# A change to a kernel

A Trainium2 kernel in raw Bass. Each change is traced through the code before it is run; then its result is given, and at the end why.

## The inputs

From the reference program:

~~~python
D_MODEL = 1024
BATCH = 1
SEQ = 256
DEPTH = 2
N_NSA_HEADS = 8
N_NSA_KV = 2
NSA_GROUP = N_NSA_HEADS // N_NSA_KV
N_SB_HEADS = 4
N_FOX_HEADS = 4
HEAD_DIM = D_MODEL // (N_NSA_HEADS + N_SB_HEADS + N_FOX_HEADS)
MIX_WIDTH = (N_NSA_HEADS + N_SB_HEADS + N_FOX_HEADS) * HEAD_DIM
ROPE_DIM = HEAD_DIM // 4
ROPE_THETA = 500000.0
CMP_BLOCK = 32
CMP_STRIDE = 16
CMP_HIDDEN = HEAD_DIM
SEL_BLOCK = 64
SEL_TOPK = 16
WINDOW = 512
Q_BLOCK = 128
SEL_Q_BLOCK = 32
MEM_LEN = 256
N_MEM_HEADS = 4
MEM_HEAD_DIM = 64
D_FF = 2816
CONV_WIDTH = 3
EPS = 1e-6
NSA_Q = N_NSA_HEADS * HEAD_DIM
NSA_KV = N_NSA_KV * HEAD_DIM
NSA_GATES = 3 * N_NSA_HEADS
SB_W = N_SB_HEADS * HEAD_DIM
FOX_W = N_FOX_HEADS * HEAD_DIM
IN_COLS = NSA_Q + 6 * NSA_KV + NSA_GATES + 3 * SB_W + 3 * FOX_W + N_FOX_HEADS
GRID_W = 64
CTX_LEN = 256
N_MIXERS = 2
RET_HEADS = 4
RET_QK_DIM = D_MODEL // RET_HEADS
RET_V_DIM = 2 * D_MODEL // RET_HEADS
RET_CHUNK = 128
DECAY_EXP_FWD = 5.0
DECAY_EXP_BWD = 5.5
def setup_inputs(seed=0):
    out = dict(first_inputs(seed))
    for name, value in second_inputs(seed + 1).items():
        if name != "x":
            out[name + "_2"] = value
    return out
def setup_inputs(seed=0):
    import zlib
    import numpy as np
    out = dict(_drawn_inputs(seed))
    spreads = {}
    factors = {'norm_mix': 3.144,
     'b_forget': 3.522,
     'cmp_pe_k': 8.0,
     'norm_cross': 8.0,
     'norm_mem': 8.0,
     'conv_b': 4.748,
     'norm_mix_2': 3.9,
     'norm_ffn_2': 6.535,
     'final_norm_2': 2.715}
    for name, (base, spread) in spreads.items():
        noise = np.random.default_rng([zlib.crc32(name.encode()), seed]).standard_normal(out[name].shape)
        drawn = base * np.exp(spread * noise) if base else spread * noise
        out[name] = __import__('jax').numpy.asarray(drawn.astype(out[name].dtype))
    for name, factor in factors.items():
        out[name] = (out[name] * factor).astype(out[name].dtype)
    return out
~~~

## The kernel

This version passes the check below. Parts that the changes do not touch are left out, as marked.

~~~python
import numpy as np
from contextlib import ExitStack
import concourse.bass as bass
from concourse import mybir
S = 256
D = 1024
KB = D // 128
DEPTH = 2
DH = 64
D_FF = 2816
FB = D_FF // 128
NC_BLK = 16
# ... lines 13 to 20 left out
RET_HEADS = 4
FIRST = [("q", 8, 2), ("kv", 14, 2), ("mkv", 4, 0), ("out", 8, 1), ("mq", 2, 0), ("mo", 2, 0),
# ... lines 23 to 30 left out
        table.append(dict(name=name, layer=i, n=n, ada=ada, steps=n // 2, r0=r, p0=p, per=2 + ada))
# ... lines 32 to 34 left out
TABLE, N_STREAM = stage_table()
def next_piece(st, i, s):
    return i * st["per"] + (st["r0"] + 2 + s * (st["per"] // 2))
def piece_place(st, i, s):
    if type(i) is int and i == 0:
        return st["r0"] + s
    return i * st["per"] + (st["r0"] + 2 - st["per"] + s * (st["per"] // 2))
# ... lines 42 to 109 left out
    for half, pos in enumerate((t // 64, t % 64)):
# ... lines 111 to 128 left out
        self.eng, self.sem, self.n, self.i, self.per = eng, sem, 0, None, 0
# ... lines 130 to 136 left out
        self.i, self.per, self.n_in = i, per, self.n
# ... lines 138 to 140 left out
def transformer(nc, xT_d, memT_d, ctxT_d, stream_d, vecs_d, const_d, rope1_d, rope2_d, decay_d,
# ... lines 142 to 145 left out
    with ctx:
        def sb(name, shape, dt=F32):
            return ctx.enter_context(nc.sbuf_tensor(name, shape, dt))
        def sem(name):
            return ctx.enter_context(nc.semaphore(name))
# ... lines 151 to 154 left out
        AH = sb("AH", [128, KB, 2, S], F32R)
# ... lines 156 to 192 left out
        mod = sb("mod", [128, DEPTH, 48])
# ... lines 194 to 198 left out
        def at(name, shape, kb, dt=F32):
# ... lines 200 to 218 left out
        acc = [ctx.enter_context(nc.psum_tensor(f"acc{i}", [128, 512], F32)) for i in range(4)]
        proj = [ctx.enter_context(nc.psum_tensor(f"proj{i}", [128, 512], F32)) for i in range(2)]
        ob = [ctx.enter_context(nc.psum_tensor(f"ob{i}", [128, 512], F32)) for i in range(2)]
# ... lines 222 to 230 left out
        consumed = sem("consumed")
        wh_ready = sem("wh_ready")
        mm_done = sem("mm_done")
        bank_free = [sem("bank_free0"), sem("bank_free1")]
        sq_ready, sq_used, rms_ready = sem("sq_ready"), sem("sq_used"), sem("rms_ready")
        t_ready, nh_ready, nl_ready = sem("t_ready"), sem("nh_ready"), sem("nl_ready")
        x_ready = sem("x_ready")
        a_chain, v_chain, p_chain = sem("a_chain"), sem("v_chain"), sem("p_chain")
        setup_a, setup_v, setup_p = sem("setup_a"), sem("setup_v"), sem("setup_p")
        gwh_ready, gwl_ready, gate_mm, gates_ready, fa_ready, fl_ready, fw_ready, cc_mm, cc_ready = (
            sem(n) for n in ("gwh_ready", "gwl_ready", "gate_mm", "gates_ready", "fa_ready", "fl_ready", "fw_ready", "cc_mm", "cc_ready"))
        rope_mm, cos_done, rope_done = sem("rope_mm"), sem("cos_done"), sem("rope_done")
        turn_mm, turned = sem("turn_mm"), sem("turned")
        kb_ready, hid_mm, hid_ready, cmp_mm, kc_ready, vc_ready = (
            sem(n) for n in ("kb_ready", "hid_mm", "hid_ready", "cmp_mm", "kc_ready", "vc_ready"))
        cs_mm, cs_ready, ce_ready, pc_ready, pct_mm, pct_ready = (
            sem(n) for n in ("cs_mm", "cs_ready", "ce_ready", "pc_ready", "pct_mm", "pct_ready"))
        sc_ready, max_ready, exp_ready, p_ready, t_mm, pt_ready, pv_done = (
            sem(n) for n in ("sc_ready", "max_ready", "exp_ready", "p_ready", "t_mm", "pt_ready", "pv_done"))
        ln_ready, sp_ready, cut_ready = (sem(n) for n in ("ln_ready", "sp_ready", "cut_ready"))
        oh_ready, ol_ready = sem("oh_ready"), sem("ol_ready")
        tap_ready, silu_ready, prod_ready, fh_ready, fl2_ready = (
            sem(n) for n in ("tap_ready", "silu_ready", "prod_ready", "fh_ready", "fl2_ready"))
        ada_ready, mod_mm, mod_ready, ret_sc, ret_w, ret_o, ret_sq, ret_ms, ret_rms, ret_t, ret_h, ret_l = (
# ... lines 255 to 260 stand in the diff
            for j in range(4):
                for g in range(2):
                    for branch in (1, 2):
                        out.append(dict(kind="soft", b=j, g=g, q=P[64 * g:64 * g + 64, j, :],
                                        k=P[64 * g:64 * g + 64, 8 + branch, :], v=2 * (branch - 1),
                                        gate=(g * 4 + j) * 3 + branch, first=False))
            for b, kind, q, k, v in ((6, "fox", 6, 13, 8), (4, "stick", 4, 11, 4)):
# ... lines 268 to 287 left out
        def loop(eng, steps, step, chain=None, per=0, peel=False):
# ... lines 289 to 299 left out
        def _(sp):
# ... lines 301 to 308 left out
            def ask(r, turn, s):
                sp.wait_ge(consumed, r - (RING - 1))
# ... lines 311 to 313 left out
                sp.sem_inc(loaded, 1)
# ... lines 315 to 320 left out
            for r in range(N_STREAM - LAG, N_STREAM):
                sp.wait_ge(arrived[r % RING], 16 * (r // RING + 1))
                sp.sem_inc(loaded, 1)
# ... lines 324 to 328 left out
        def _(act):
            A = nc.scalar.activation
            chain = Chain(act, a_chain)
            n = dict(norm=0, split=0, x=0, q=0, u=0, soft=0, stick=0, o=0, tap=0, pair=0, ret=0)
# ... lines 333 to 342 stand in the diff
                        if not last:
                            split(next_piece(st, i, s), s)
                        elif k + 1 < len(TABLE):
                            split(TABLE[k + 1]["r0"] + s, s)
                        if evac:
                            evac(i, s)
                loop(act, st["steps"], step, chain, per, peel)
                if evac:
                    n["q"] += st["steps"]
            def upper(step, count):
                act.wait_ge(prod_ready, count)
                A(FH[:, step, :], prod[:], ACT.Copy).then_inc(fh_ready, 1)
            def copy_to(dst, scale=1.0):
                def evac(i, s):
                    A(dst(i * 2 + s), proj[s][:, 0:S], ACT.Copy, scale=scale).then_inc(bank_free[s], 1)
                return evac
            def square(src, m, kb):
# ... lines 360 to 370 stand in the diff
                n["norm"] += 1
                if final:
                    return
                m = n["split"]
                n["split"] += 1
                for kb in range(KB):
                    act.wait_ge(t_ready, 8 * m + kb + 1)
                    A(AH[:, kb, sel, :], scr2[:, kb % 4, :], ACT.Identity,
                      bias=0.0 if shift is None else shift[:, kb:kb + 1]).then_inc(nh_ready, 1)
                    if ahead is not None:
                        square(ahead, n["norm"], kb)
            def x_is(count):
                act.wait_ge(x_ready, count)
# ... lines 384 to 437 left out
            for i in range(DEPTH):
                k0 = i * len(FIRST)
# ... lines 440 to 470 left out
                for t, (dst, bank) in enumerate(((Vt[:, 0:4, :], proj[0]), (Vt[:, 4:8, :], proj[1]), (Vt[:, 8:12, :], ob[0]),
                                                 (Vm[:], acc[0]))):
                    act.wait_ge(turn_mm, 4 * i + t + 1)
                    A(dst, bank[:].rearrange("p (a n) -> p a n", a=4), ACT.Copy).then_inc(turned, 1)
# ... lines 475 to 489 left out
                A(hidv[:], proj[0][:, 0:NC_BLK].unsqueeze(1).to_broadcast([128, 8, NC_BLK]), ACT.Silu).then_inc(hid_ready, 1)
                act.wait_ge(hid_mm, 2 * i + 2)
                A(hidk[:], proj[1][:, 0:NC_BLK], ACT.Silu).then_inc(hid_ready, 1)
                act.preload_act_table_set("natural_log_exp_and_others")
                act.wait_ge(cmp_mm, 2 * i + 2)
                A(kcmp[:], misc[:, 0:NC_BLK], ACT.Copy).then_inc(kc_ready, 1)
                act.wait_ge(cs_ready, i + 1)
                A(cs[:], cs[:], ACT.Exp).then_inc(ce_ready, 1)
# ... lines 498 to 511 stand in the diff
                    else:
                        j = step + FB
                    w2 = vecs[:, bass.ds(V_CW + i * 2 * FB * 3 + 2 * 2 * FB + j, 1)]
                    cb = vecs[:, bass.ds(V_CB + i * 2 * FB + j, 1)]
                    if s == 0 and not is_first(step):
                        act.wait_ge(prod_ready, step + n["pair"])
                    A(cv[:, s, :], proj[s][:, 0:S], ACT.Identity, bias=cb, scale=w2).then_inc(tap_ready, 1)
                    if s == 1:
                        act.wait_ge(bank_free[0], step + (n["q"] + 2))
                        A(cv[:, 0, :], cv[:, 0, :], ACT.Silu).then_inc(silu_ready, 1)
                def up_upper(step, s):
                    if s == 0 and not is_first(step):
                        upper(step - 1, step + n["pair"])
                act.preload_act_table(ACT.Silu)
# ... lines 526 to 536 stand in the diff
                        A(cv[:, 0, :], proj[0][:, 0:S], ACT.Silu).then_inc(bank_free[0], 1)
                    else:
                        act.wait_ge(bank_free[1], step + (q + 1))
# ... lines 540 to 548 stand in the diff
            act.dma_start(rope2[:], rope2_d).then_inc(in_rope2, 16)
            x_is(n["x"])
            act.wait_ge(in_ctx, 16)
            norm(x, shift=mod[:, 0, 0:8], ahead=ctxT)
            norm(ctxT, shift=modc[:, 0:8], sel=1, squared=True)
            weights(K, copy_to(lambda j: Q2[:, j, :]))
            def gate(i, s):
                A(G2[:, i * 2 + s, :], proj[s][:, 0:S], ACT.Silu).then_inc(bank_free[s], 1)
            act.preload_act_table(ACT.Silu)
            weights(K + 1, gate)
            def keys(i, s):
                A(K2[:, i * 2 + s, :], proj[s][:], ACT.Copy, scale=256 ** -0.5).then_inc(bank_free[s], 1)
            weights(K + 2, keys)
            def values(i, s):
                act.wait_ge(turn_mm, i * 2 + (4 * DEPTH + s - 1))
                A(scr1[:, 2 * s:2 * s + 2, :].rearrange("p a n -> p (a n)"), proj[s][:], ACT.Copy).then_inc(bank_free[s], 1)
            weights(K + 3, values)
            act.wait_ge(rope_done, 2 * DEPTH + 8)
            act.dma_start(D2[:, 0, :], decay_d[0]).then_inc(in_decay[0], 16)
            for h in range(RET_HEADS):
# ... lines 569 to 572 left out
                o = ob if h % 2 == 0 else proj
                for b in range(2):
                    act.wait_ge(ret_o, h + 1)
                    A(scr2[:, 2 * b:2 * b + 2, :].rearrange("p a n -> p (a n)"), o[b][:], ACT.Square).then_inc(ret_sq, 1)
                act.wait_ge(ret_ms, h + 1)
# ... lines 578 to 587 stand in the diff
                    act.wait_ge(bank_free[1], i + (q + 1))
                    A(cv[:, 0, :], proj[0][:, 0:S], ACT.Copy).then_inc(bank_free[0], 1)
            weights(K + 7, conv_in)
            q2 = n["q"]
            act.wait_ge(bank_free[1], q2 + 1)
            def conv_gate(i, s):
                A(cv[:, s, :], CU[:, i * 2 + s, 1:S + 1], ACT.Copy,
                  scale=vecs[:, bass.ds(i * 2 + (V_CW2 + KB + s), 1)]).then_inc(tap_ready, 1)
            def conv_upper(i, s):
# ... lines 597 to 611 stand in the diff
            def ada_piece(r, j, ctx_too, last):
                dve.wait_ge(loaded, r + 1)
                dve.wait_ge(consumed, r if last else r - 1)
                g, kb = j // KB, j % KB
                ins = V.scalar_tensor_tensor(out=ada[:, g, :], in0=ring[:, r % RING, :], scalar=csilu[:, bass.ds(kb, 1)],
                                             in1=ada[:, g, :], op0=ALU.mult, op1=ALU.add)
                if ctx_too:
# ... lines 619 to 625 stand in the diff
                        ada_piece(ada_place(st, i, a, last), i * st["ada"] + (j0 + a), both, last)
                    if last:
# ... lines 628 to 633 stand in the diff
                        if not last:
                            split(next_piece(st, i, s), i * 2 + (st["p0"] + 2 + s), s)
                        elif k + 1 < len(TABLE):
                            split(TABLE[k + 1]["r0"] + s, TABLE[k + 1]["p0"] + s, s)
                        if evac:
                            if not before:
                                dve.wait_ge(mm_done, i * 2 + (st["p0"] + s + 1))
                            evac(i, s)
                        if not last and s >= 2 - st["ada"]:
                            ada(s - (2 - st["ada"]))
                both = min(max(ctx_to - j0, 0) // max(st["ada"], 1), st["steps"] - 1)
                if peel:
                    part(0, False, both > 0)
                for a, b, flag in ((1 if peel else 0, both, True), (max(both, 1 if peel else 0), st["steps"] - 1, False)):
                    if b > a:
                        with dve.Fori(a, b) as i:
                            chain.enter(i, per)
                            chain.n -= a * per
                            chain.n_in -= a * per
                            part(i, False, flag)
                        chain.i = None
                        chain.n = chain.n_in + per * b
                part(st["steps"] - 1, True, j0 + st["steps"] * st["ada"] <= ctx_to)
                if evac:
                    n["q"] += st["steps"]
            def lower(step, count):
                dve.wait_ge(fh_ready, count)
                V.tensor_tensor(FL[:, step, :], prod[:], FH[:, step, :].bitcast(F32), ALU.subtract).then_inc(fl2_ready, 1)
            def norm(src, gain, sel=0, shift=None, final=None):
                m = n["norm"]
                dve.wait_ge(rms_ready, m + 1)
                chain.link(V.reciprocal(rstd[:], rms[:]))
                m = n["split"]
                def low(kb):
                    dve.wait_ge(nh_ready, 8 * m + kb + 1)
                    hi = AH[:, kb, sel, :].bitcast(F32)
                    if shift is None:
                        V.tensor_tensor(AL[:, kb, sel, :], scr2[:, kb % 4, :], hi, ALU.subtract).then_inc(nl_ready, 1)
                    else:
                        V.scalar_tensor_tensor(out=AL[:, kb, sel, :], in0=scr2[:, kb % 4, :], scalar=shift[:, kb:kb + 1],
                                               in1=hi, op0=ALU.add, op1=ALU.subtract).then_inc(nl_ready, 1)
                for kb in range(KB):
                    if final:
                        V.scalar_tensor_tensor(out=final[0][:, kb, :], in0=src[:, kb, :], scalar=gain[:, kb:kb + 1], in1=rstd[:],
                                               op0=ALU.mult, op1=ALU.mult).then_inc(final[1], 1)
                        continue
                    if kb >= 4:
                        dve.wait_ge(nl_ready, 8 * m + kb - 3)
                    V.scalar_tensor_tensor(out=scr2[:, kb % 4, :], in0=src[:, kb, :], scalar=gain[:, kb:kb + 1], in1=rstd[:],
                                           op0=ALU.mult, op1=ALU.mult).then_inc(t_ready, 1)
                    if kb:
                        low(kb - 1)
                if not final:
                    low(KB - 1)
# ... lines 688 to 706 stand in the diff
                def prob(u):
                    return scr1[:, 2 * (u % 2):2 * (u % 2) + 2, :].rearrange("p a n -> p (a n)")
                def first(v):
                    u, un = u0 + v, units[v]
                    dve.wait_ge(sc_ready, u + 1)
                    if un["kind"] == "stick":
# ... lines 713 to 716 left out
                def second(v):
                    u, un = u0 + v, units[v]
                    if un["kind"] == "stick":
                        dve.wait_ge(ln_ready, n["stick"] + 1)
                        V.scalar_tensor_tensor(out=prob(u)[:, 0:384], in0=acc[u % 2][:, 0:384], scalar=0.0, in1=prob(u)[:, 0:384],
                                               op0=ALU.max, op1=ALU.add).then_inc(sp_ready, 1)
                        n["stick"] += 1
                        return
                    dve.wait_ge(exp_ready, n["soft"] + 1)
# ... lines 726 to 732 left out
                            ins = V.tensor_scalar(p, p, r, gates[:, qt, un["gate"]:un["gate"] + 1], ALU.mult, ALU.mult)
# ... lines 734 to 759 left out
            for i in range(DEPTH):
                k0 = i * len(FIRST)
# ... lines 762 to 782 left out
                for part, (b0, nb, banks) in enumerate(((0, 4, (0, 1)), (8, 3, (2, 3)))):
                    dve.wait_ge(rope_mm, 2 * i + part + 1)
                    for c, bank in enumerate(banks):
                        w = min(2, nb - 2 * c)
                        V.tensor_tensor(scr1[:, 2 * c:2 * c + w, :], acc[bank][:, 0:w * S].rearrange("p (a n) -> p a n", a=w),
                                        rope1[:, 1, :].unsqueeze(1).to_broadcast([128, w, S]), ALU.mult).then_inc(v_chain, 1)
# ... lines 789 to 791 left out
                    V.tensor_tensor(P[:, b0:b0 + nb, :], P[:, b0:b0 + nb, :], scr1[:, 0:nb, :], ALU.add).then_inc(rope_done, 1)
                    dve.wait_ge(rope_done, 2 * i + part + 1)
                dve.wait_ge(cmp_mm, 2 * i + 1)
                V.tensor_tensor(VCb[:].rearrange("p j (g e) -> p j g e", g=2),
                                ob[0][:, 0:128].rearrange("p (g e) -> p g e", g=2).unsqueeze(1).to_broadcast([128, 4, 2, 64]),
                                const[:, C_BM:C_BM + 8].rearrange("p (j g) -> p j g", g=2).unsqueeze(3).to_broadcast([128, 4, 2, 64]),
                                ALU.mult).then_inc(vc_ready, 1)
# ... lines 799 to 808 left out
                chain.link(V.tensor_reduce(cmx[:], cs[:], AX.X, ALU.add))
                chain.link(V.tensor_scalar(cmx[:], cmx[:], 1e-30, None, ALU.max))
                chain.link(V.reciprocal(cmx[:], cmx[:]))
# ... lines 812 to 825 stand in the diff
                    cw = V_CW + i * 2 * FB * 3
                    dve.wait_ge(tap_ready, step * 2 + (n["tap"] + s + 1))
                    chain.link(V.scalar_tensor_tensor(out=cv[:, s, 1:S], in0=proj[s][:, 0:S - 1], scalar=vecs[:, bass.ds(j + (cw + 2 * FB), 1)],
                                                      in1=cv[:, s, 1:S], op0=ALU.mult, op1=ALU.add))
                    V.scalar_tensor_tensor(out=cv[:, s, 2:S], in0=proj[s][:, 0:S - 2], scalar=vecs[:, bass.ds(j + cw, 1)],
                                           in1=cv[:, s, 2:S], op0=ALU.mult, op1=ALU.add).then_inc(bank_free[s], 1)
                    if s == 1:
                        dve.wait_ge(bank_free[1], step + (n["q"] + 2))
                        dve.wait_ge(silu_ready, step + (n["pair"] + 1))
                        if not is_first(step):
                            dve.wait_ge(fl2_ready, step + n["gated"])
                        V.tensor_tensor(prod[:], cv[:, 0, :], cv[:, 1, :], ALU.mult).then_inc(prod_ready, 1)
                def up_lower(step, s):
                    if s == 0 and not is_first(step):
                        lower(step - 1, step + n["gated"])
                weights(k0 + 6, up_lower, per=2, peel=True, before=up)
                dve.wait_ge(prod_ready, n["pair"] + FB)
                lower(FB - 1, n["gated"] + FB)
# ... lines 844 to 851 stand in the diff
                    ins = V.tensor_tensor(modc[:], ob[0][:, 48:64], vecs[:, V_ADAB:V_ADAB + 16], ALU.add)
                chain.link(ins)
                dve.sem_inc(mod_ready, 1)
            K = DEPTH * len(FIRST)
            norm(x, vecs[:, V_FINAL1:V_FINAL1 + KB], final=(x, x_ready))
            n["x"] += KB
            dve.wait_ge(x_ready, n["x"])
# ... lines 859 to 862 left out
            def second_ffn(k, layer):
                norm(x, gs[:, 2 + 2 * layer, :], shift=mod[:, layer, 24:32])
                q = n["q"] + 1
                gated = n["gated"]
                def product(step, s):
                    if s == 0:
                        return
                    dve.wait_ge(bank_free[0], step + (q + 1))
                    dve.wait_ge(fl2_ready, step + gated)
                    V.tensor_tensor(prod[:], cv[:, 0, :], proj[1][:, 0:S], ALU.mult).then_inc(bank_free[1], 1)
                def swiglu(step, s):
                    if s == 1:
# ... lines 875 to 882 stand in the diff
            weights(K)
            weights(K + 1)
            weights(K + 2)
            n["q"] += 4 + 8 + 4
            st = TABLE[K + 3]
            def turned_out(i, s, m):
                dve.wait_ge(turn_mm, m)
                V.tensor_copy(V2[:, :, bass.ds(i * 256 + s * 128, 128)], acc[s][:].rearrange("p (a n) -> p a n", a=4)).then_inc(turned_v, 1)
# ... lines 891 to 917 left out
            def decayed(h):
# ... lines 919 to 922 left out
                for b in range(2):
                    V.tensor_tensor(scr1[:, 2 * b:2 * b + 2, :].rearrange("p a n -> p (a n)"), acc[b][:],
                                    D2[:, h % 2, 512 * b:512 * b + 512], ALU.mult).then_inc(ret_w, 1)
            decayed(0)
            for h in range(RET_HEADS):
# ... lines 928 to 937 left out
                V.tensor_tensor(g4, g4, rstd[:].unsqueeze(1).to_broadcast([128, 4, S]), ALU.mult).then_inc(ret_t, 1)
                dve.wait_ge(ret_h, h + 1)
                hi = AH[:, 2 * h:2 * h + 2, :, :].rearrange("p a b n -> p (a b) n")
# ... lines 941 to 948 stand in the diff
            def conv_in(i, s):
                if s == 1:
                    dve.wait_ge(bank_free[0], i + (q + 2))
                    V.tensor_tensor(CU[:, i, 1:S + 1], cv[:, 0, :], proj[1][:, 0:S], ALU.mult).then_inc(bank_free[1], 1)
            dve.wait_ge(setup_p, 2 + DEPTH)
            weights(K + 7, conv_in)
            dve.wait_ge(bank_free[1], n["q"] + 1)
            def conv_gate(i, s):
                dve.wait_ge(tap_ready, i * 2 + (n["tap"] + s + 1))
                for tap, c in ((0, 0), (2, 2)):
                    chain.link(V.scalar_tensor_tensor(out=cv[:, s, :], in0=CU[:, i * 2 + s, c:c + S],
                                                      scalar=vecs[:, bass.ds(i * 2 + (V_CW2 + tap * KB + s), 1)],
                                                      in1=cv[:, s, :], op0=ALU.mult, op1=ALU.add))
                V.tensor_tensor(prod[:], cv[:, s, :], proj[s][:, 0:S], ALU.mult).then_inc(bank_free[s], 1)
            def conv_lower(i, s):
                dve.wait_ge(fh_ready, i * 2 + (n["gated"] + s + 1))
                V.tensor_tensor(FL[:, i * 2 + s, :], prod[:], FH[:, i * 2 + s, :].bitcast(F32), ALU.subtract).then_inc(fl2_ready, 1)
# ... lines 966 to 973 stand in the diff
        def _(pool):
            G = nc.gpsimd
            G.memset(w2bd[:], 0.0).then_inc(p_chain, 1)
            pool.wait_ge(p_chain, 1)
            pool.sem_inc(setup_p, 1)
            links = 1
            stick = 0
            for i in range(DEPTH):
                if i:
                    pool.wait_ge(mod_ready, i)
                    pool.wait_ge(mm_done, TABLE[i * len(FIRST)]["p0"])
# ... lines 985 to 987 left out
                def compressed_rows(links, which, blk, dst):
# ... lines 989 to 992 left out
                    for half in range(2):
                        G.tensor_tensor(out[:, 16 * half:16 * half + 16, 0:N_CMP], rows[:, :, half:half + N_CMP],
                                        vecs[:, pe0 + 16 * half:pe0 + 16 * half + 16].unsqueeze(2).to_broadcast([128, 16, N_CMP]),
                                        ALU.add).then_inc(p_chain, 1)
# ... lines 997 to 1009 left out
                for v, un in enumerate(units_first()):
                    if un["kind"] == "stick":
                        u = u0 + v
                        stick += 1
                        pool.wait_ge(sp_ready, stick)
# ... lines 1015 to 1020 left out
            for what in (Q2, K2):
                for h in range(RET_HEADS):
                    pool.wait_ge(rope_mm, 2 * DEPTH + rot + 1)
                    G.tensor_tensor(what[:, 2 * h:2 * h + 2, 0:S], what[:, 2 * h:2 * h + 2, 0:S],
                                    rope2[:, 128:128 + 2 * S].rearrange("p (a n) -> p a n", a=2), ALU.mult).then_inc(cos_done, 1)
                    rot += 1
            pool.wait_ge(mm_done, TABLE[DEPTH * len(FIRST) + 6]["p0"])
            G.memset(CU[:, :, 0:1], 0.0).then_inc(p_chain, 1)
            G.memset(CU[:, :, S + 1:S + 2], 0.0).then_inc(p_chain, 1)
            pool.wait_ge(p_chain, links + 2)
            pool.sem_inc(setup_p, 1)
# ... lines 1032 to 1038 stand in the diff
                return WH[:, s, 128 * t:128 * t + 128]
            def lower(s, t):
                return WL[:, s, 128 * t:128 * t + 128]
            def norm(split=True):
                m = n["norm"]
                n["split"] += split
                for kb in range(KB):
                    pe.wait_ge(sq_ready, 8 * m + kb + 1)
                    mm(misc[:, 0:S], ones, scr1[:, kb % 4, :], kb == 0, kb == KB - 1).then_inc(sq_used, 1)
                n["norm"] += 1
            def make(k, hi, lo, w=S, fresh=False):
# ... lines 1050 to 1076 stand in the diff
                def half(t):
                    return acc[t // 2][:, t % 2 * S:t % 2 * S + S]
                def step(i, first):
                    for s in range(2):
                        pe.wait_ge(wh_ready, i * 2 + (st["p0"] + s + 1))
                        for t in range(8):
                            mm(half(t), upper(s, t), hi(i, s), first and s == 0 and t % 2 == 0, False)
                            mm(half(t), upper(s, t), lo(i, s), False, False)
                        pe.wait_ge(consumed, piece_place(st, i, s) + 1)
# ... lines 1086 to 1097 stand in the diff
                def flat(buf, u):
                    return buf[:, 2 * (u % 2):2 * (u % 2) + 2, :].rearrange("p a n -> p (a n)")
                def scores(v):
                    u, un = u0 + v, units[v]
                    bank = acc[u % 2]
# ... lines 1103 to 1108 left out
                    if un["kind"] == "stick":
                        mm(bank[:, 0:256], k[:, 0:128], q, True, False)
                        mm(bank[:, 256:384], k[:, 128:256], q[:, 128:256], False, False).then_inc(sc_ready, 1)
# ... lines 1112 to 1122 left out
                def turn(v):
# ... lines 1124 to 1136 left out
                    blocks = ((0, 0), (128, 256), (256, 128), (384, 384)) if un["kind"] == "full" else ((0, 0), (128, 128), (256, 256))
# ... lines 1138 to 1140 left out
                def values(v):
                    u, un = u0 + v, units[v]
                    bank = ob[(n["o"]) % 2]
# ... lines 1144 to 1175 left out
            for i in range(DEPTH):
                k0 = i * len(FIRST)
# ... lines 1178 to 1193 left out
                for t, bank in enumerate((proj[0], proj[1], ob[0], acc[0])):
                    for c in range(4):
                        blk = 4 * t + c
                        src = mq[:, c // 2, 128 * (c % 2):128 * (c % 2) + 128] if t == 3 else \
# ... lines 1198 to 1253 left out
                pe.wait_ge(bank_free[0], n["q"] + 1)
                pe.wait_ge(bank_free[1], n["q"] + 1)
                attend(units_memory())
                pe.wait_ge(ol_ready, n["o"])
                add(k0 + 5, lambda s0, s: AH[:, s0 * 2 + s, 0, :], lambda s0, s: AL[:, s0 * 2 + s, 0, :])
                norm()
# ... lines 1260 to 1266 stand in the diff
                    for b in range(16):
                        ins = mm(ob[0][:, 48 + b:49 + b], adac[:, b // 8, 128 * (b % 8):128 * (b % 8) + 128], ones[:, 0:1], True, True)
                ins.then_inc(mod_mm, 1)
            K = DEPTH * len(FIRST)
            def second_ffn(k, gated):
                norm()
                make(k, X(AH), X(AL), fresh=True)
                pe.wait_ge(fl2_ready, gated)
# ... lines 1275 to 1281 left out
            def turn_values(s, m):
                if m is not None:
                    pe.wait_ge(turned_v, m)
                for c in range(4):
                    src = scr1[:, 2 * s + c // 2, 128 * (c % 2):128 * (c % 2) + 128]
# ... lines 1287 to 1364 left out
            add(K + 4, lambda s0, s: AH[:, s0, s, :], lambda s0, s: AL[:, s0, s, :],
                after_first=lambda: pe.wait_ge(ret_l, RET_HEADS))
# ... lines 1367 to 1376 left out
    kb, nb = w.shape[0] // 128, w.shape[1] // 128
# ... lines 1378 to 1384 left out
def layout(inp):
# ... lines 1386 to 1417 left out
    for at, (name, i, n, ada) in enumerate(STAGES):
        assert len(pieces[name, i]) == n, (name, len(pieces[name, i]), n)
        st, w = TABLE[at], pieces[name, i]
        stream[st["r0"]], stream[st["r0"] + 1] = w[0], w[1]
        for step in range(st["steps"]):
            last = step == st["steps"] - 1
# ... lines 1424 to 1447 left out
    return dict(xT=features_first(a["x"][0]), memT=features_first(a["mem"][0]), ctxT=features_first(a["ctx_2"][0]),
                stream=stream, vecs=v, const=constants(), rope1=rope_first(), rope2=rope_second(), decay=decays().reshape(RET_HEADS, 128, 4 * S),
                gw=np.ascontiguousarray(gw), w1=np.ascontiguousarray(w1), w2=np.ascontiguousarray(w2))
# ... lines 1451 to 1461 left out
~~~

## The check

Each version is built for the chip and then run in the instruction-level simulator with its race detector on. The run must end, and the outputs must be finite and agree with the reference within bounds. A version can fail by a data race, a semaphore race, a deadlock, NaN or inf, wrong values, a read of memory that it has not written, or a refusal by the build. The simulator fills memory that was never written with NaN and refuses most reads of bytes that still belong to an earlier tile. The race detector takes semaphore waits and drains, with what follows from them, as order. Queue order serves between TensorE's matmuls and transposes, except in the row-tile case below; on another engine it does not order a compute instruction's write after an earlier compute instruction's read, whatever the distance. It also counts as data races, when nothing orders them, two engines on one PSUM bank and 32-partition quadrant, reads included; two matmuls from different row tiles of one tiling mode into one bank and quadrant; and two Pool instructions in which different Q7 cores both read or both write the same 16 partitions, the cores being counted from each operand's start partition. A wait on an engine's compute instruction covers its earlier compute instructions. Most reads of SBUF or PSUM bytes last written under another tensor's name are refused, padding included.

## Change 1, to the kernel above

~~~diff
--- before.py
+++ after.py
@@ -255,6 +255,7 @@
             sem(n) for n in ("ada_ready", "mod_mm", "mod_ready", "ret_sc", "ret_w", "ret_o", "ret_sq", "ret_ms", "ret_rms", "ret_t", "ret_h", "ret_l"))
         y_ready, out_done, turned_v = sem("y_ready"), sem("out_done"), sem("turned_v")
         half_mm, in_w1_half = sem("half_mm"), sem("in_w1_half")
+        bank_done = sem("bank_done")
         block = ctx.enter_context(nc.Block())
         def units_first():
             out = []
@@ -333,10 +334,12 @@
             def split(r, s):
                 act.wait_ge(loaded, r + 1)
                 A(WH[:, s, :], ring[:, r % RING, :], ACT.Copy).then_inc(wh_ready, 1)
-            def weights(k, evac=None, per=0, peel=False, before=None):
+            def weights(k, evac=None, per=0, peel=False, before=None, tail=None):
                 st = TABLE[k]
                 def step(i, last):
                     for s in range(2):
+                        if last and s == 1 and tail:
+                            tail()
                         act.wait_ge(mm_done, i * 2 + (st["p0"] + s + 1))
                         if before:
                             before(i, s)
@@ -360,11 +363,16 @@
                 if kb >= 4:
                     act.wait_ge(sq_used, 8 * m + kb - 3)
                 A(scr1[:, kb % 4, :], src[:, kb, :], ACT.Square).then_inc(sq_ready, 1)
-            def norm(src, shift=None, sel=0, waits=lambda kb: None, final=False, squared=False, ahead=None):
+            def squares(blocks):
+                def go():
+                    for kb in range(KB):
+                        x_is(n["x"] + kb // blocks + 1)
+                        square(x, n["norm"], kb)
+                return go
+            def norm(src, shift=None, sel=0, final=False, squared=False, ahead=None):
                 m = n["norm"]
                 if not squared:
                     for kb in range(KB):
-                        waits(kb)
                         square(src, m, kb)
                 act.wait_ge(sq_used, 8 * m + 8)
                 A(rms[:], misc[:, 0:S], ACT.Sqrt, bias=eps, scale=1.0 / D).then_inc(rms_ready, 1)
@@ -498,14 +506,14 @@
                 act.wait_ge(pct_mm, i + 1)
                 A(PcT[:], proj[1][:, 0:S], ACT.Copy).then_inc(pct_ready, 1)
                 attend(units_first())
-                weights(k0 + 3)
+                weights(k0 + 3, tail=squares(2))
                 n["x"] += 4
-                norm(x, waits=lambda kb: x_is(n["x"] - 4 + kb // 2 + 1))
+                norm(x, squared=True)
                 weights(k0 + 4, copy_to(lambda j: mq[:, j, :], 64 ** -0.5))
                 attend(units_memory())
-                weights(k0 + 5)
+                weights(k0 + 5, tail=squares(2))
                 n["x"] += 4
-                norm(x, waits=lambda kb: x_is(n["x"] - 4 + kb // 2 + 1))
+                norm(x, squared=True)
                 def up(step, s):
                     if s == 0:
                         j = step
@@ -526,11 +534,11 @@
                 weights(k0 + 6, up_upper, peel=True, before=up)
                 upper(FB - 1, n["pair"] + FB)
                 n["pair"] += FB
-                weights(k0 + 7)
+                weights(k0 + 7, tail=squares(2) if i == DEPTH - 1 else None)
                 n["x"] += 4
             K = DEPTH * len(FIRST)
             def second_ffn(k, layer, first):
-                norm(x, shift=mod[:, layer, 24:32], waits=lambda kb: x_is(n["x"] - 8 + kb + 1))
+                norm(x, shift=mod[:, layer, 24:32], squared=True)
                 q = n["q"] + 1
                 def swiglu(step, s):
                     if s == 0:
@@ -540,9 +548,9 @@
                         A(FH[:, step, :], prod[:], ACT.Copy).then_inc(fh_ready, 1)
                 act.preload_act_table(ACT.Silu)
                 weights(k, swiglu)
-                weights(k + 1)
+                weights(k + 1, tail=squares(1))
                 n["x"] += 8
-            norm(x, waits=lambda kb: x_is(n["x"] - 4 + kb // 2 + 1), final=True)
+            norm(x, squared=True, final=True)
             n["x"] += 8
             act.wait_ge(mod_ready, 2)
             act.dma_start(ctxT[:], ctxT_d).then_inc(in_ctx, 16)
@@ -578,10 +586,10 @@
                 A(rms[:], acc[2][:, 0:S], ACT.Sqrt, bias=eps, scale=1.0 / 512).then_inc(ret_rms, 1)
                 act.wait_ge(ret_t, h + 1)
                 A(AH[:, 2 * h:2 * h + 2, :, :].rearrange("p a b n -> p (a b) n"), G2[:, 4 * h:4 * h + 4, :], ACT.Copy).then_inc(ret_h, 1)
-            weights(K + 4)
+            weights(K + 4, tail=squares(1))
             n["x"] += 8
             second_ffn(K + 5, 0, True)
-            norm(x, shift=mod[:, 1, 0:8], waits=lambda kb: x_is(n["x"] - 8 + kb + 1))
+            norm(x, shift=mod[:, 1, 0:8], squared=True)
             q = n["q"]
             def conv_in(i, s):
                 if s == 0:
@@ -597,15 +605,15 @@
                 act.wait_ge(bank_free[s], i + (q2 + 2))
                 A(FH[:, i * 2 + s, :], prod[:], ACT.Copy).then_inc(fh_ready, 1)
             weights(K + 8, conv_upper, before=conv_gate)
-            weights(K + 9)
+            weights(K + 9, tail=squares(1))
             n["x"] += 8
             second_ffn(K + 10, 1, False)
-            norm(x, waits=lambda kb: x_is(n["x"] - 8 + kb + 1), final=True)
+            norm(x, squared=True, final=True)
         @block.vector
         def _(dve):
             V = nc.vector
             chain = Chain(dve, v_chain)
-            n = dict(norm=0, split=0, q=0, u=0, soft=0, stick=0, o=0, tap=0, pair=0, gated=0, x=0)
+            n = dict(norm=0, split=0, q=0, u=0, soft=0, stick=0, o=0, tap=0, pair=0, gated=0, x=0, bank=0)
             def split(r, p, s):
                 dve.wait_ge(wh_ready, p + 1)
                 V.tensor_tensor(WL[:, s, :], ring[:, r % RING, :], WH[:, s, :].bitcast(F32), ALU.subtract).then_inc(consumed, 1)
@@ -619,7 +627,21 @@
                     ins = V.scalar_tensor_tensor(out=adac[:, g, :], in0=ring[:, r % RING, :], scalar=csilu[:, bass.ds(kb + KB, 1)],
                                                  in1=adac[:, g, :], op0=ALU.mult, op1=ALU.add)
                 ins.then_inc(consumed, 1)
-            def weights(k, evac=None, per=0, j0=0, ctx_to=0, peel=False, before=None):
+            def residual(gate):
+                for b in range(4):
+                    n["bank"] += 1
+                    dve.wait_ge(bank_done, n["bank"])
+                    if gate is None:
+                        V.tensor_tensor(x[:, 2 * b:2 * b + 2, :], x[:, 2 * b:2 * b + 2, :],
+                                        acc[b][:].rearrange("p (a n) -> p a n", a=2), ALU.add).then_inc(x_ready, 1)
+                        n["x"] += 1
+                        continue
+                    for kb in (2 * b, 2 * b + 1):
+                        V.scalar_tensor_tensor(out=x[:, kb, :], in0=acc[b][:, kb % 2 * S:kb % 2 * S + S], scalar=gate[:, kb:kb + 1],
+                                               in1=x[:, kb, :], op0=ALU.mult, op1=ALU.add).then_inc(x_ready, 1)
+                    n["x"] += 2
+                dve.wait_ge(x_ready, n["x"])
+            def weights(k, evac=None, per=0, j0=0, ctx_to=0, peel=False, before=None, gate=None, into_x=False):
                 st = TABLE[k]
                 def part(i, last, both):
                     def ada(a):
@@ -628,6 +650,8 @@
                         for a in range(st["ada"]):
                             ada(a)
                     for s in range(2):
+                        if last and s == 1 and into_x:
+                            residual(gate)
                         if before:
                             dve.wait_ge(mm_done, i * 2 + (st["p0"] + s + 1))
                             before(i, s)
@@ -688,19 +712,6 @@
                     dve.wait_ge(nl_ready, 8 * m + 8)
                     n["split"] += 1
                 n["norm"] += 1
-            def residual(k, gate=None):
-                dve.wait_ge(mm_done, TABLE[k]["p0"] + TABLE[k]["n"])
-                if gate is None:
-                    for b in range(4):
-                        V.tensor_tensor(x[:, 2 * b:2 * b + 2, :], x[:, 2 * b:2 * b + 2, :],
-                                        acc[b][:].rearrange("p (a n) -> p a n", a=2), ALU.add).then_inc(x_ready, 1)
-                    n["x"] += 4
-                else:
-                    for b in range(KB):
-                        V.scalar_tensor_tensor(out=x[:, b, :], in0=acc[b // 2][:, b % 2 * S:b % 2 * S + S], scalar=gate[:, b:b + 1],
-                                               in1=x[:, b, :], op0=ALU.mult, op1=ALU.add).then_inc(x_ready, 1)
-                    n["x"] += KB
-                dve.wait_ge(x_ready, n["x"])
             def attend(units):
                 u0, U = n["u"], len(units)
                 ready = [0] * U
@@ -812,14 +823,12 @@
                 chain.link(V.tensor_tensor(cmx[:], cmx[:], gates[:].rearrange("p t (h b) -> p t h b", b=3)[:, :, :, 0], ALU.mult))
                 V.tensor_tensor(cs[:], cs[:], cmx[:].unsqueeze(3).to_broadcast([128, 2, 8, NC_BLK]), ALU.mult).then_inc(pc_ready, 1)
                 attend(units_first())
-                weights(k0 + 3, j0=22)
-                residual(k0 + 3)
+                weights(k0 + 3, j0=22, into_x=True)
                 norm(x, vecs[:, V_CROSS + i * KB:V_CROSS + (i + 1) * KB])
                 weights(k0 + 4)
                 n["q"] += 1
                 attend(units_memory())
-                weights(k0 + 5)
-                residual(k0 + 5)
+                weights(k0 + 5, into_x=True)
                 norm(x, vecs[:, V_FFN + i * KB:V_FFN + (i + 1) * KB])
                 def up(step, s):
                     j = step + s * FB
@@ -844,8 +853,7 @@
                 n["tap"] += 2 * FB
                 n["pair"] += FB
                 n["gated"] += FB
-                weights(k0 + 7, j0=26)
-                residual(k0 + 7)
+                weights(k0 + 7, j0=26, into_x=True)
                 dve.wait_ge(mod_mm, i + 1)
                 ins = V.tensor_tensor(mod[:, i, :], ob[0][:, 0:48], vecs[:, V_ADAB + 48 * i:V_ADAB + 48 * (i + 1)], ALU.add)
                 if i == 0:
@@ -875,8 +883,7 @@
                         lower(step, step + (gated + 1))
                 weights(k, swiglu, before=product)
                 n["gated"] += FB
-                weights(k + 1)
-                residual(k + 1, mod[:, layer, 40:48])
+                weights(k + 1, gate=mod[:, layer, 40:48], into_x=True)
             norm(x, gs[:, 0, :], shift=mod[:, 0, 0:8])
             dve.wait_ge(in_ctx, 16)
             norm(ctxT, gs[:, 1, :], sel=1, shift=modc[:, 0:8])
@@ -941,8 +948,7 @@
                 V.tensor_tensor(AL[:, 2 * h:2 * h + 2, :, :].rearrange("p a b n -> p (a b) n"), g4, hi.bitcast(F32),
                                 ALU.subtract).then_inc(ret_l, 1)
             dve.wait_ge(ret_l, RET_HEADS)
-            weights(K + 4)
-            residual(K + 4, mod[:, 0, 16:24])
+            weights(K + 4, gate=mod[:, 0, 16:24], into_x=True)
             second_ffn(K + 5, 0)
             norm(x, gs[:, 3, :], shift=mod[:, 1, 0:8])
             q = n["q"]
@@ -966,8 +972,7 @@
                 dve.wait_ge(fl2_ready, i * 2 + (n["gated"] + s + 1))
             weights(K + 8, conv_lower, per=4, before=conv_gate)
             n["gated"] += 8
-            weights(K + 9)
-            residual(K + 9, mod[:, 1, 16:24])
+            weights(K + 9, gate=mod[:, 1, 16:24], into_x=True)
             second_ffn(K + 10, 1)
             norm(x, vecs[:, V_FINAL:V_FINAL + KB], final=(ybuf, y_ready))
         @block.gpsimd
@@ -1032,7 +1037,7 @@
         @block.tensor
         def _(pe):
             T = nc.tensor
-            n = dict(norm=0, split=0, q=0, u=0, soft=0, o=0)
+            n = dict(norm=0, split=0, q=0, u=0, soft=0, o=0, bank=0)
             def mm(out, lhsT, rhs, start, stop):
                 return T.matmul(out, lhsT, rhs, start=start, stop=stop, skip_group_check=True)
             def upper(s, t):
@@ -1050,27 +1055,41 @@
                 st = TABLE[k]
                 q = n["q"] + 1
                 normed = 8 * (n["split"] - 1)
-                def step(i, fresh):
+                def step(i):
                     for s in range(2):
                         pe.wait_ge(wh_ready, i * 2 + (st["p0"] + s + 1))
                         pe.wait_ge(bank_free[s], i + q)
                         for kb in range(KB):
-                            if fresh and s == 0:
-                                pe.wait_ge(nh_ready, normed + kb + 1)
                             mm(proj[s][:, 0:w], upper(s, kb), hi(kb), kb == 0, False)
-                            if fresh and s == 0:
-                                pe.wait_ge(nl_ready, normed + kb + 1)
                             mm(proj[s][:, 0:w], upper(s, kb), lo(kb), False, False)
                         pe.wait_ge(consumed, piece_place(st, i, s) + 1)
                         for kb in range(KB):
                             ins = mm(proj[s][:, 0:w], lower(s, kb), hi(kb), False, kb == KB - 1)
                         ins.then_inc(mm_done, 1)
+                def first_step():
+                    pe.wait_ge(wh_ready, st["p0"] + 2)
+                    for s in range(2):
+                        pe.wait_ge(bank_free[s], q)
+                    for kb in range(KB):
+                        pe.wait_ge(nh_ready, normed + kb + 1)
+                        for s in range(2):
+                            mm(proj[s][:, 0:w], upper(s, kb), hi(kb), kb == 0, False)
+                        pe.wait_ge(nl_ready, normed + kb + 1)
+                        for s in range(2):
+                            mm(proj[s][:, 0:w], upper(s, kb), lo(kb), False, False)
+                    for s in range(2):
+                        pe.wait_ge(consumed, piece_place(st, 0, s) + 1)
+                        for kb in range(KB):
+                            ins = mm(proj[s][:, 0:w], lower(s, kb), hi(kb), False, kb == KB - 1)
+                        ins.then_inc(mm_done, 1)
                 alone = 1 if st["ada"] or fresh else 0
-                if alone:
-                    step(0, fresh)
+                if fresh:
+                    first_step()
+                elif alone:
+                    step(0)
                 if st["steps"] > alone:
                     with pe.Fori(alone, st["steps"]) as i:
-                        step(i, False)
+                        step(i)
                 n["q"] += st["steps"]
             def add(k, hi, lo, after_first=None):
                 st = TABLE[k]
@@ -1086,12 +1105,35 @@
                         for t in range(8):
                             ins = mm(half(t), lower(s, t), hi(i, s), False, False)
                         ins.then_inc(mm_done, 1)
-                step(0, True)
-                if after_first:
-                    after_first()
-                if st["steps"] > 1:
-                    with pe.Fori(1, st["steps"]) as i:
+                def last_step(i, first):
+                    for s in range(2):
+                        pe.wait_ge(wh_ready, i * 2 + (st["p0"] + s + 1))
+                        if s == 1:
+                            pe.wait_ge(consumed, piece_place(st, i, s) + 1)
+                        for t in range(8):
+                            mm(half(t), upper(s, t), hi(i, s), first and s == 0 and t % 2 == 0, False)
+                            ins = mm(half(t), upper(s, t), lo(i, s), False, False)
+                            if s == 1:
+                                ins = mm(half(t), lower(s, t), hi(i, s), False, False)
+                                if t % 2:
+                                    ins.then_inc(bank_done, 1)
+                        if s == 0:
+                            pe.wait_ge(consumed, piece_place(st, i, s) + 1)
+                            for t in range(8):
+                                ins = mm(half(t), lower(s, t), hi(i, s), False, False)
+                            ins.then_inc(mm_done, 1)
+                    pe.wait_ge(bank_done, n["bank"] + 4)
+                    pe.sem_inc(mm_done, 1)
+                    n["bank"] += 4
+                if st["steps"] == 1:
+                    last_step(0, True)
+                else:
+                    step(0, True)
+                    if after_first:
+                        after_first()
+                    with pe.Fori(1, st["steps"] - 1) as i:
                         step(i, False)
+                    last_step(st["steps"] - 1, False)
             def attend(units, before=None):
                 u0, U = n["u"], len(units)
                 softs = [n["soft"] + sum(w["kind"] != "stick" for w in units[:v + 1]) for v in range(U)]
@@ -1260,7 +1302,7 @@
                 make(k0 + 6, X(AH), X(AL), fresh=True)
                 pe.wait_ge(fl2_ready, FB * (i + 1))
                 add(k0 + 7, lambda s0, s: FH[:, s0 * 2 + s, :], lambda s0, s: FL[:, s0 * 2 + s, :])
-                pe.wait_ge(consumed, TABLE[k0 + 8]["r0"] + 2)
+                pe.wait_ge(consumed, TABLE[k0 + 8]["r0"])
                 for b in range(48):
                     ins = mm(ob[0][:, b:b + 1], ada[:, b // 8, 128 * (b % 8):128 * (b % 8) + 128], ones[:, 0:1], True, True)
                 if i == 0:
~~~

### Trace

1. The diff by hunk.
 - New semaphore `bank_done`.
 - ACT `weights` gets `tail`, run at the last step before s=1's `mm_done` wait. `squares(blocks)` fills `scr1` from `x`, and `norm` loses `waits`.
 - ACT call sites: k0+3, k0+5, k0+7 (last layer only), K+4, k+1 and K+9 take a tail, and the next norm is `squared=True`.
 - DVE `residual(gate)` goes bank by bank on `bank_done`, inside `weights` at the last s=1.
 - PE `make`: the fresh step interleaves s over `proj[0]` and `proj[1]`.
 - PE `add`: new `last_step`, reordered by t, with `bank_done` and a plain `sem_inc(mm_done)`.
 - PE wait before the ada matmuls: `consumed` lowered from r0+2 to r0.

2. `bank_done` counts. In `last_step` at s=1, each t runs upper·hi, upper·lo, lower·hi, and odd t increments: t=1,3,5,7, four in all. `half(t)` is `acc[t // 2]`, so the increment at t=1 closes `acc[0]`, and so on. Contributions of s=0 and earlier steps precede on the PE queue, and the Trainium skill's TensorE page has matmuls start and complete in program order. DVE raises `n["bank"]` by 1 per bank and waits 1..4, then 5..8. Every printed PE `add` meets an `into_x` stage; the `add` calls for k0+3, k+1 and K+9 are left out.

3. Can DVE read `acc[0]` while PE writes the same bank? After t=1 PE goes on to `acc[1]`, another bank, and never returns to `acc[0]` in this step. The next PE work is `norm`, in `misc`, or the mod matmuls, in `ob[0]`. Later writes to `acc` follow a norm whose eighth `sq_ready` needs the last `x_ready`, where a tail stands. Layer 0's k0+7 has no tail; its following norm is left out.

4. `mm_done` at the last piece. The old form put it on a matmul; now `pe.wait_ge(bank_done, n["bank"] + 4)` precedes `pe.sem_inc(mm_done, 1)`. The skill's PSUM page warns that a sequencer increment alone is no completion signal. Here the wait on a matmul-attached count stands in front, so the increment follows the last matmul. The s=0 increment sits on an earlier matmul, so the count climbs in order: p0+n-1, then p0+n. No second increment can meet either wait.

5. Loop shapes in `add`. "out" has n=8: steps 4, so step 0, `Fori(1, 3)`, last_step(3). Down has 22 pieces: step 0, `Fori(1, 10)`, last_step(10). "mo" has n=2: one step, `last_step(0, True)`; `piece_place` with int 0 gives r0+s. For i=3, s=1 it gives 3·per+r0+2-per+per//2, the position of `next_piece(st, 2, 1)`: 2·per+r0+2+per//2. Equal. `after_first` is dropped for one step only; K+4, indexed by `AH[:, s0, s, :]` over 8 blocks, has 8 steps. The start flag remains on even t at s=0 of the first step, so each bank is cleared once.

6. Does the last step deadlock? Take k0+5, steps 1. PE s=0 needs wh p0+1 and consumed r0+1, s=1 needs p0+2 and r0+2; ACT and DVE made these in stage k0+4. At s=0 ACT waits `mm_done` p0+1 and splits the next piece 0; DVE splits WL. At s=1 ACT enters the tail, and DVE enters `residual`, waiting for `bank_done`. PE's s=1 needs neither. DVE raises `x_ready`; ACT squares kb 0..3 freely, and kb 4 waits `sq_used` 8m+1. That comes from PE's `norm()`, printed directly after `add(k0+5, ...)`; PE reaches it after `last_step`. Then ACT takes `mm_done` and splits s=1, and DVE follows through `wh_ready`. The chain closes.

7. The same question at k0+7 in layer 1, where PE has work before the norm. PE waits `consumed >= TABLE[k0+8]["r0"]`. With the old r0+2 this would need DVE's split of r0+1, hence ACT past its tail, hence PE's norm: a cycle. With r0 it needs only pieces below r0. Is `ada` complete by then? The stage has 2 + 10·per + ada pieces with per=4, ada=2: 44 = 2·11 + 2·11. In the last part `for a in range(st["ada"]): ada(a)` runs before the s loop, so the r0-th increment is that of the last ada piece, j = 26+21 = 47, the forty-eighth. One engine increments `consumed`, and each increment covers earlier ones. The ada matmuls see all writes. DVE reaches `mod_mm` only after its split, which ACT enables after the norm; PE does not wait for DVE between the mod matmuls and what follows in the printed lines. The lines between there and the first `norm()` of the second half are left out.

8. `ob[0]` under the weaker wait: its previous attend readers are covered by `pe.wait_ge(ol_ready, n["o"])` before k0+5's add. The extra two counts protected neither `ada` nor `ob[0]`.

9. `WH`/`WL` slot 1 while PE runs s=1: ACT overwrites `WH[:, 1]` only after full `mm_done`; DVE's `WL[:, 1]` write waits for that `wh_ready`. Slot 0 is freed by the s=0 increment, which follows its lower matmuls. Covered.

10. Counts in the tail. `go` reads `n["x"]` at call time, before the `+= 4` or `+= 8` that follows `weights`. For blocks=2, kb 0..7 wait base+1,1,2,2,3,3,4,4 against one `x_ready` per two-block bank. For blocks=1, base+1..8 against eight gated increments. `n["norm"]` does not move between the tail and `norm(squared=True)`, so m agrees. `squares` names `x_is`, defined later in the same scope but before any call.

11. `scr1` written earlier in ACT's order: could an older reader or writer still be active? kb 0 waits on `x_ready`, which follows DVE's earlier work and, through `bank_done`, all earlier PE reads of probabilities, retention weights and prior squares. `misc`: PE's first norm matmul waits `sq_ready`, issued by ACT behind its earlier `Sqrt` read, and behind DVE's earlier work through `x_ready`.

12. Writes to `x` in `residual`: ACT's old squares precede `rms_ready`, which DVE awaited in the prior norm. DVE's own reads in norm feed `t_ready`, then `nh_ready`, awaited by DVE. The closing `dve.wait_ge(x_ready, n["x"])` covers the next DVE reads. The gated operands are as in the removed function: one PSUM input, `x` and a pointer scalar in SBUF.

13. `first_step`: it waits wh p0+2 and both `bank_free` counts q. Both pieces are split in the preceding stage's last step, before ACT and DVE start the norm, so early waiting adds no dependence on step 0. Starts at kb=0 go to two separate banks. Each kb waits `nh_ready` before hi and `nl_ready` before lo; the lower pass follows `consumed` r0+s+1, and `mm_done` rises s=0 then s=1. `Fori(alone, ...)` begins at 1, as before.

14. Weighing. No fault follows from the printed lines. The riskiest new access is the ada matmul read under `consumed >= r0`, closed by the ada pieces running before the s loop of the last part. Next is ACT's tail blocking on PE's norm, closed in the printed case by `norm()` following `add`. What remains is the left-out lines: some `add` calls, and PE's order before the first norm of the second half. The forecast is a pass.

Verdict before the run: it passes the check (chance of passing: 86 in 100).

### Result

The version passed the check.

## Why change 1 passed

A near version deadlocked:

~~~text
DeadlockException: Deadlock detected!
simulate(): machine quiescent with 43 timeline(s) still parked — deadlock:
  core 0 I-11610: parked on SemWait { wait: SyncWait { sync_type: semaphore, id: 121, ant_name: Some("consumed"), wait_mode: sem_ge_reg, wait_value: None, wait_reg: Some("SP_tmp_107") }, receive_overhead_ns: 0 }
  core 0 I-1829: parked on SemWait { wait: SyncWait { sync_type: semaphore, id: 127, ant_name: Some("sq_used"), wait_mode: sem_ge_imm, wait_value: Some(65), wait_reg: None }, receive_overhead_ns: 8 }
[cut]
~~~

From that version to this one:

~~~diff
--- before.py
+++ after.py
@@ -1303,5 +1303,5 @@
                 pe.wait_ge(fl2_ready, FB * (i + 1))
                 add(k0 + 7, lambda s0, s: FH[:, s0 * 2 + s, :], lambda s0, s: FL[:, s0 * 2 + s, :])
-                pe.wait_ge(consumed, TABLE[k0 + 8]["r0"] + 2)
+                pe.wait_ge(consumed, TABLE[k0 + 8]["r0"])
                 for b in range(48):
                     ins = mm(ob[0][:, b:b + 1], ada[:, b // 8, 128 * (b % 8):128 * (b % 8) + 128], ones[:, 0:1], True, True)
~~~

The riskiest place is layer 1's stage k0+7, where ACT got `tail=squares(2) if i == DEPTH - 1 else None`. The tail runs before ACT's last split of that stage, so next-stage piece r0+1 reaches `wh_ready`, and then DVE's `consumed`, only after all eight squares. Square kb 4 waits `sq_used` 8m+1, which PE's following norm supplies.

Between its `add` and that norm, PE runs the mod matmuls behind `pe.wait_ge(consumed, TABLE[k0 + 8]["r0"])`. That count needs only pieces below r0. The last is the second ada piece, which DVE consumes before the s loop of the last part, so `ada` is complete and PE goes on.

The near version asked for r0+2, closing the circle: PE on `consumed`, DVE's split on ACT, ACT on `sq_used`. Its message shows `sq_used` parked at 65, which is 8·8+1: kb 4 of the norm with m=8, likely the one after layer 1. SP parked on `consumed` is likely a consequence; no PE wait is in the printed part. The rule comes from the code's own wait chain.

On a chip. No chip run of this version is shown, and a pass in the simulator leaves that open.

The trace in hindsight. The forecast was right. Step 7 decided it: it derived the circle under r0+2 and showed by count that r0 still covers `ada` (44 = 22 + 22 pieces; j = 26 + 21 = 47, the forty-eighth).

Step 13 is false in "Both pieces are split in the preceding stage's last step, before ACT and DVE start the norm": after k0+5, ACT's eight squares of that norm come before its split of piece 1. It does no harm, because PE's norm needs only the squares.

Steps 2, 3 and 7 left unseen `add` calls, layer 0's untailed stage and the order before the second half's first norm open; the pass settles these for the checker.

To carry over. When work that needs a later engine's progress is moved ahead of a split, find every wait on that split's count standing before the progress. Lower such a wait only to the count that still covers the data it guards.
